# A change to a kernel

A Trainium2 kernel in Tile for eight cores. Each change is traced through the code before it is run; then its result is given, and at the end why.

## The inputs

From the reference program:

~~~python
D_MODEL = 1024
BATCH = 1
SEQ = 256
DEPTH = 2
CTX_LEN = 256
GRID_W = 64
MIX_WIDTH = D_MODEL
ATTN_HEAD_DIM = 64
ATTN_HEADS = MIX_WIDTH // (2 * ATTN_HEAD_DIM)
ATTN_KV_HEADS = ATTN_HEADS // 4
ATTN_GROUP = ATTN_HEADS // ATTN_KV_HEADS
ATTN_WIDTH = ATTN_HEADS * ATTN_HEAD_DIM
KV_WIDTH = ATTN_KV_HEADS * ATTN_HEAD_DIM
WINDOW = 128
BLOCK = 128
ROPE_BASE = 10000.0
RET_HEADS = 4
RET_WIDTH = MIX_WIDTH - ATTN_WIDTH
RET_V_DIM = RET_WIDTH // RET_HEADS
RET_QK_DIM = RET_V_DIM // 2
RET_QK_WIDTH = RET_HEADS * RET_QK_DIM
CHUNK = 128
IN_WIDTH = ATTN_WIDTH + 2 * KV_WIDTH + 2 * RET_QK_WIDTH + 2 * RET_WIDTH
D_FF = 256 * ((8 * D_MODEL // 3 + 255) // 256)
FFN_RESIDUAL = 0.5
N_MOD = 9
RMS_EPS = 1e-6
GN_EPS = 1e-5
NEG_INF = -1e30
kernel_name = 'hybrid_swa_retention_macaron_dit'
_drawn_inputs = setup_float32
def setup_float32(seed: int = 0) -> dict:
    key = jax.random.key(0)
    ks = jax.random.split(key, 18)
    nrm = jax.random.normal
    f32 = jnp.float32
    base_logit = jnp.log(2.0 ** (5.0 + jnp.arange(RET_HEADS, dtype=f32)) - 1.0)
    return {
        'x': nrm(ks[0], (BATCH, SEQ, D_MODEL), f32),
        'c': nrm(ks[1], (BATCH, D_MODEL), f32),
        'ctx': nrm(ks[2], (BATCH, CTX_LEN, D_MODEL), f32),
        'c_ctx': nrm(ks[3], (D_MODEL,), f32),
        'ada_w': nrm(ks[4], (DEPTH, D_MODEL, N_MOD * D_MODEL), f32) * (0.5 * D_MODEL ** -0.5),
        'ada_b': nrm(ks[5], (DEPTH, N_MOD * D_MODEL), f32) * 0.01,
        'norm_pre': 1.0 + 0.05 * nrm(ks[6], (DEPTH, 3, D_MODEL), f32),
        'norm_post': 1.0 + 0.05 * nrm(ks[7], (DEPTH, 3, D_MODEL), f32),
        'ffn1_wi': nrm(ks[8], (DEPTH, D_MODEL, 2 * D_FF), f32) * D_MODEL ** -0.5,
        'ffn1_wo': nrm(ks[9], (DEPTH, D_FF, D_MODEL), f32) * D_FF ** -0.5,
        'ffn2_wi': nrm(ks[10], (DEPTH, D_MODEL, 2 * D_FF), f32) * D_MODEL ** -0.5,
        'ffn2_wo': nrm(ks[11], (DEPTH, D_FF, D_MODEL), f32) * D_FF ** -0.5,
        'w_in': nrm(ks[12], (DEPTH, D_MODEL, IN_WIDTH), f32) * D_MODEL ** -0.5,
        'w_out': nrm(ks[13], (DEPTH, MIX_WIDTH, D_MODEL), f32) * MIX_WIDTH ** -0.5,
        'attn_sink': 0.5 * nrm(ks[14], (DEPTH, ATTN_HEADS), f32),
        'ret_decay_fwd': base_logit + 0.05 * nrm(ks[15], (DEPTH, RET_HEADS), f32),
        'ret_decay_bwd': base_logit + 0.05 * nrm(ks[16], (DEPTH, RET_HEADS), f32),
        'ret_gn': 1.0 + 0.05 * nrm(ks[17], (DEPTH, RET_WIDTH), f32),
    }
def setup_float32(seed=0):
    import zlib
    import numpy as np
    out = dict(_drawn_inputs(seed))
    spreads = {}
    factors = {}
    for name, (base, spread) in spreads.items():
        noise = np.random.default_rng([zlib.crc32(name.encode()), seed]).standard_normal(out[name].shape)
        drawn = base * np.exp(spread * noise) if base else spread * noise
        out[name] = jnp.asarray(drawn.astype(out[name].dtype))
    for name, factor in factors.items():
        out[name] = (out[name] * factor).astype(out[name].dtype)
    return out
def setup_inputs():
    return {k: jnp.asarray(v).astype(jnp.bfloat16) for k, v in setup_float32(0).items()}
~~~

## The kernel

This version passes the check below.

~~~python
import numpy as np
from math import inf
import concourse.bass as bass
from concourse import mybir
BF = mybir.dt.bfloat16
F32 = mybir.dt.float32
ALU = mybir.AluOpType
ACT = mybir.ActivationFunctionType
AX = mybir.AxisListType
G = [list(range(8))]
SH = ("core_a", "core_b", "hbm")
D = 1024
FF = 2816
FS = FF // 8
NPS, NST = 5, 3
FT = [(0, 128), (128, 128), (256, 96)]
class Plan:
    def __init__(self, slots):
        self.free = {"P": 0.0, "A": 0.0, "D": 0.0, "C": 0.0, "N": 0.0}
        self.slots = {k: [0.0] * n for k, n in slots.items()}
        self.held = {}
        self.ev = {}
        self.tasks = []
        self.n = 0
    def add(self, gen, rank=0):
        self.tasks.append([gen, None, rank, self.n])
        self.n += 1
        self.step(self.tasks[-1], None)
    def step(self, t, val):
        try:
            t[1] = t[0].send(val)
        except StopIteration:
            self.tasks.remove(t)
    def rel(self, key, time):
        kind, i = self.held.pop(key)
        self.slots[kind][i] = time
    def run(self):
        while self.tasks:
            best = None
            for t in self.tasks:
                r = t[1]
                if r[0] == "W":
                    if r[1] in self.ev:
                        best = (-1, 0, 0, 0, t, None)
                        break
                    continue
                e, cost, ready = r[:3]
                prio = r[3] if len(r) > 3 else 0
                start = max(ready, self.free[e])
                for kind, key in (r[4] if len(r) > 4 else ()):
                    start = max(start, min(self.slots[kind]))
                if start == inf:
                    continue
                b = (start, prio, t[2], t[3], t)
                if best is None or b[:4] < best[:4]:
                    best = b
            assert best is not None, [(t[1], t[3]) for t in self.tasks]
            t = best[4]
            r = t[1]
            if r[0] == "W":
                self.step(t, self.ev[r[1]])
                continue
            end = best[0] + r[1]
            self.free[r[0]] = end
            for kind, key in (r[4] if len(r) > 4 else ()):
                i = self.slots[kind].index(min(self.slots[kind]))
                self.slots[kind][i] = inf
                self.held[key] = (kind, i)
            self.step(t, end)
def input_shard_spec():
    return {
        "ffn1_wo": (None, SH, None),
        "ffn2_wo": (None, SH, None),
    }
def _tables():
    import ml_dtypes
    bf = ml_dtypes.bfloat16
    t = np.arange(256)
    nf = 16
    inv = (10000.0 ** (-np.arange(nf, dtype=np.float32) / nf)).astype(np.float32)
    invr = (10000.0 ** (-np.linspace(0.0, 1.0, 32, dtype=np.float32))).astype(np.float32)
    cos = np.zeros((128, 256), np.float32)
    sin = np.zeros((128, 256), np.float32)
    perm = np.zeros((128, 128), np.float32)
    for d in range(64):
        j = d % 32
        pos = (t // 64) if d < 32 else (t % 64)
        a = pos.astype(np.float32) * inv[j % 16]
        cos[d] = np.cos(a)
        sin[d] = np.sin(a) * (-1.0 if j < 16 else 1.0)
        perm[d ^ 16, d] = 1.0
        a = t.astype(np.float32) * invr[j]
        cos[64 + d] = np.cos(a)
        sin[64 + d] = np.sin(a) * (-1.0 if d < 32 else 1.0)
        perm[64 + (d ^ 32), 64 + d] = 1.0
    q = np.arange(128)
    m0 = np.where(q[None, :] > q[:, None], -1e30, 0.0)
    m1 = np.where(q[:, None] > q[None, :], -1e30, 0.0)
    cb = np.concatenate([np.eye(128), perm, np.full((128, 128), 1.0 / 1024),
                         np.full((128, 128), 1.0 / 128), m0, m1, np.eye(128) - 1.0 / 128], axis=1).astype(bf)
    cf = np.concatenate([cos, sin], axis=1).astype(np.float32)
    return cb, cf
def kernel(tc, ins, outs):
    nc = tc.nc
    V, S, PE, PL, SP = nc.vector, nc.scalar, nc.tensor, nc.gpsimd, nc.sync
    out = outs[0]
    from contextlib import ExitStack
    with ExitStack() as es:
        es.enter_context(nc.allow_low_precision(reason="bf16 storage of fp32-accumulated values"))
        es.enter_context(nc.allow_non_contiguous_dma(reason="small vectors"))
        cp = es.enter_context(tc.sbuf_pool(name="const", bufs=1))
        wp = es.enter_context(tc.sbuf_pool(name="wts", bufs=1))
        xp = es.enter_context(tc.sbuf_pool(name="xch", bufs=1))
        sp = es.enter_context(tc.sbuf_pool(name="work", bufs=3))
        pp = es.enter_context(tc.psum_pool(name="ps", bufs=NPS))
        pst = es.enter_context(tc.psum_pool(name="pst", bufs=NST))
        S.preload_act_table_set("natural_log_exp_and_others")
        pid = SP.partition_id()
        pid2 = pid // 2
        pid4 = pid // 4
        pidx = pid + 1 - (pid % 2) * 2
        cb_np, cf_np = _tables()
        cbd = nc.inline_tensor(cb_np, name="cb_tab")
        cfd = nc.inline_tensor(cf_np, name="cf_tab")
        recv = [xp.tile([128, 8, 128], BF, name=f"recv{s}") for s in range(4)]
        uall = [xp.tile([128, 8, 128], BF, name=f"uall{s}") for s in range(4)]
        ypb = [xp.tile([128, 8, 128], BF, name=f"ypb{s}") for s in range(4)]
        ub = [xp.tile([128, 128], BF, name=f"ub{s}") for s in range(4)]
        ma = [xp.tile([128, 8, 4], F32, name="ma0"), xp.tile([128, 8, 14], F32, name="ma1"),
              xp.tile([128, 8, 18], F32, name="ma2")]
        ml = [xp.tile([128, 4], F32, name="ml0"), xp.tile([128, 14], F32, name="ml1"),
              xp.tile([128, 18], F32, name="ml2")]
        oall = [xp.tile([16, 8, D], BF, name=f"oall{s}") for s in range(2)]
        osb = [xp.tile([16, D], BF, name=f"osb{s}") for s in range(2)]
        vec = cp.tile([112, 128], BF, name="vec")
        S.dma_start(out=vec[96:104, :], in_=ins["c"].rearrange("o (k p) -> (o k) p", p=128))
        S.dma_start(out=vec[104:112, :], in_=ins["c_ctx"].rearrange("(k p) -> k p", p=128))
        S.dma_start(out=vec[0:48, :], in_=ins["norm_pre"].rearrange("l i (k p) -> (l i k) p", p=128))
        S.dma_start(out=vec[48:96, :], in_=ins["norm_post"].rearrange("l i (k p) -> (l i k) p", p=128))
        cb = cp.tile([128, 7, 128], BF, name="cb")
        S.dma_start(out=cb[:], in_=cbd[:].rearrange("p (a b) -> p a b", b=128))
        ident, perm, ones_d, ones_h = cb[:, 0, :], cb[:, 1, :], cb[:, 2, :], cb[:, 3, :]
        masks = [cb[:, 4, :], cb[:, 5, :]]
        cent = cb[:, 6, :]
        GRP = [(0, 0, 2), (0, 2048, 7), (1, 0, 9)]
        adab_t = [cp.tile([n, 128], BF, name=f"adab{g}") for g, (_, _, n) in enumerate(GRP)]
        arow = [0, 2, 9]
        adaw = {}
        W = {}
        flow = []
        def load(out, in_, depth=3):
            ins_ = SP.dma_start(out=out, in_=in_).ins
            if len(flow) >= depth:
                tc.add_manual_dep(ins_, flow[-depth].name, mybir.DependencyInfo(
                    mybir.DependencyClass.Sync, mybir.DependencyReason.DATA), reason="bounded load depth")
            flow.append(ins_)
        def load_ada(g):
            l, c0, n = GRP[g]
            if l not in adaw:
                adaw[l] = wp.tile([128, 8, 1152], BF, name=f"adaw{l}", tag="ada")
            o = 256 if g == 1 else 0
            src = ins["ada_w"][l].rearrange("(k p) n -> p k n", p=128)
            for k in range(0, 8, 2):
                load(out=adaw[l][:, k:k + 2, o:o + n * 128], in_=src[:, k:k + 2, bass.ds(pid * (n * 128) + c0, n * 128)])
            load(out=adab_t[g][:],
                 in_=ins["ada_b"][l, bass.ds(pid * (n * 128) + c0, n * 128)].rearrange("(j p) -> j p", p=128))
        def load_ffn(l, f):
            wi = wp.tile([128, 8, 2, FS], BF, name=f"wi{l}{f}", tag="wi", bufs=2)
            src = ins[f"ffn{f}_wi"][l].rearrange("(k p) (g n) -> p k g n", p=128, g=2)
            for kh in range(2):
                for g in range(2):
                    load(out=wi[:, kh * 4:kh * 4 + 4, g, :],
                         in_=src[:, kh * 4:kh * 4 + 4, g, bass.ds(pid * FS, FS)])
            wo = wp.tile([128, 3, D], BF, name=f"wo{l}{f}", tag="wo", bufs=2)
            for j, (o, n) in enumerate(FT):
                load(out=wo[0:n, j, :], in_=ins[f"ffn{f}_wo"][l][o:o + n, :])
            W[(l, f)] = (wi, wo)
        def load_mix(l):
            wm = wp.tile([128, 8, 8, 64], BF, name=f"wm{l}")
            src = ins["w_in"][l].rearrange("(k p) n -> p k n", p=128)
            offs = [pid * 64, pid2 * 64 + 768, pid4 * 64 + 512, pid2 * 64 + 1024,
                    pid4 * 64 + 640, pidx * 64 + 1280, pid * 64 + 1280, pid * 64 + 1792]
            for c, o in enumerate(offs):
                load(out=wm[:, :, c, :], in_=src[:, :, bass.ds(o, 64)])
            wo = wp.tile([128, D], BF, name=f"wmo{l}")
            load(out=wo[0:64, :], in_=ins["w_out"][l][bass.ds(pid * 64, 64), :])
            load(out=wo[64:128, :], in_=ins["w_out"][l][bass.ds(pid * 64 + 512, 64), :])
            W[(l, "m")] = (wm, wo)
        xin = cp.tile([64, D], BF, name="xin")
        for s in range(4):
            src = ins["x" if s < 2 else "ctx"][0]
            SP.dma_start(out=xin[s * 16:s * 16 + 16, :], in_=src[bass.ds(pid * 16 + (s % 2) * 128, 16), :])
        load_ada(0)
        load_ffn(0, 1)
        load_ada(1)
        cf = cp.tile([128, 2, 256], F32, name="cf")
        SP.dma_start(out=cf[:], in_=cfd[:].rearrange("p (a b) -> p a b", b=256))
        rd = cp.tile([128, 4], BF, name="rd")
        sk = cp.tile([128, 2], BF, name="sk")
        gn = cp.tile([128, 2], BF, name="gn")
        load_mix(0)
        for l in range(2):
            for j, nm in enumerate(("ret_decay_fwd", "ret_decay_bwd")):
                SP.dma_start(out=rd[:, 2 * l + j:2 * l + j + 1],
                             in_=ins[nm][l:l + 1, bass.ds(pid2, 1)].partition_broadcast(128)[:, 0, :])
            SP.dma_start(out=sk[:, l:l + 1], in_=ins["attn_sink"][l:l + 1, bass.ds(pid, 1)].partition_broadcast(128)[:, 0, :])
            SP.dma_start(out=gn[64:128, l:l + 1], in_=ins["ret_gn"][l, bass.ds(pid * 64, 64)].unsqueeze(1))
        load_ffn(0, 2)
        load_ada(2)
        load_ffn(1, 1)
        load_mix(1)
        load_ffn(1, 2)
        NSEM = 48
        cc = es.enter_context(tc.collective(
            replica_groups=G, sems=NSEM,
            shared_outs=[t[:] for t in (*recv, *uall, *ma, *oall)]))
        semi = iter(cc.sems)
        def gather(dst, src):
            rv = next(semi)
            n = cc.remote_dma_broadcast_einops(dst[:], src, remote_sem=rv, repeat="R p f -> S p R f")
            cc.wait_inc(rv, n, acquire=[dst[:]])
        def a2a(s):
            rv = next(semi)
            n = cc.remote_dma_broadcast_einops(recv[s][:], ypb[s][:], remote_sem=rv, rearrange="R p S f -> S p R f")
            cc.wait_inc(rv, n, acquire=[recv[s][:]])
        ET = mybir.EngineType
        es.enter_context(tc.manual_schedule(engines={ET.PE, ET.Activation, ET.DVE, ET.Pool}))
        plan = Plan({"ps": NPS, "st": NST})
        X, Y1 = 0.2, 0.13
        def Dc(n):
            return 0.07 + n / 960
        def Ac(n):
            return 0.1 + n / 1250
        def Pc(n):
            return n * 0.066
        eps6 = cp.tile([128, 1], F32, name="eps6")
        V.memset(eps6[:], 1e-6)
        eps5 = cp.tile([128, 1], F32, name="eps5")
        V.memset(eps5[:], 1e-5)
        iot = cp.tile([128, 256], F32, name="iot")
        PL.iota(iot[:], pattern=[[1, 256]], base=0, channel_multiplier=-1, allow_small_or_imprecise_dtypes=True)
        vt = cp.tile([128, 112], F32, name="vt")
        pv = pp.tile([128, 112], BF, name="pv", tag="ps")
        PE.transpose(pv[:], vec[:], ident[0:112, 0:112])
        V.tensor_copy(out=vt[:], in_=pv[:])
        npre, npost = vt[:, 0:48], vt[:, 48:96]
        ct = cp.tile([128, 8, 2], BF, name="ct")
        th = sp.tile([128, 16], F32, name="th")
        S.activation(th[:], vt[:, 96:112], ACT.Exp, scale=-1.0)
        V.tensor_scalar(th[:], th[:], 1.0, None, ALU.add)
        V.reciprocal(th[:], th[:])
        V.tensor_tensor(ct[:].rearrange("p k s -> p s k"), vt[:, 96:112].rearrange("p (s k) -> p s k", s=2),
                        th[:].rearrange("p (s k) -> p s k", s=2), ALU.mult)
        hp = cp.tile([128, 4, 8, 16], F32, name="h")
        pt = pp.tile([128, 8, 64], BF, name="pt", tag="ps")
        for k in range(8):
            PE.transpose(pt[:, k, :], xin[:, k * 128:(k + 1) * 128], ident[0:64, 0:64])
        V.tensor_copy(out=hp[:], in_=pt[:].rearrange("p k (s t) -> p s k t", s=4))
        h = [hp[:, s] for s in range(4)]
        MODV = {}
        MOD = {}
        abt = cp.tile([128, 18], F32, name="abt")
        def mod_in(l, i):
            A = cp.tile([128, 2, 8], F32, name=f"A{l}{i}")
            o = l * 24 + i * 8
            V.scalar_tensor_tensor(A[:], MODV[(l, 3 * i + 1)], 1.0,
                                   npre[:, o:o + 8].unsqueeze(1).to_broadcast([128, 2, 8]), ALU.add, ALU.mult)
            MOD[(l, i, "A")] = A
            MOD[(l, i, "B")] = MODV[(l, 3 * i)]
        def mod_out(l, i):
            GP = cp.tile([128, 2, 8], F32, name=f"GP{l}{i}")
            o = l * 24 + i * 8
            V.scalar_tensor_tensor(GP[:], MODV[(l, 3 * i + 2)], 1.0 if i == 1 else 0.5,
                                   npost[:, o:o + 8].unsqueeze(1).to_broadcast([128, 2, 8]), ALU.mult, ALU.mult)
            MOD[(l, i, "G")] = GP
        def ada(g, t0):
            l, c0, n = GRP[g]
            if g == 2:
                e = yield ("W", ("kv", 0, 1))
                t0 = e + 6
            o = 256 if g == 1 else 0
            a0 = arow[g]
            e = yield ("P", .07, t0, 3, [("st", f"pa{g}")])
            pa = pst.tile([128, 16], BF, name="pa", tag="st")
            PE.transpose(pa[:, 0:n], adab_t[g][:], ident[0:n, 0:n])
            e = yield ("D", .1, e + X, 1)
            V.tensor_copy(out=abt[:, a0:a0 + n], in_=pa[:, 0:n])
            plan.rel(f"pa{g}", e)
            pm = None
            for j in range(n):
                e = yield ("P", .5, t0, 3, [("st", f"pm{g}")] if j == 0 else [])
                if j == 0:
                    pm = pst.tile([128, n, 2], F32, name="pm", tag="st")
                for k in range(8):
                    PE.matmul(pm[:, j, :], lhsT=adaw[l][:, k, o + j * 128:o + j * 128 + 128], rhs=ct[:, k, :],
                              start=(k == 0), stop=(k == 7))
            e = yield ("D", .1, e + X)
            V.tensor_tensor(ml[g][:].rearrange("p (n s) -> p n s", s=2), pm[:],
                            abt[:, a0:a0 + n].unsqueeze(2).to_broadcast([128, n, 2]), ALU.add)
            plan.rel(f"pm{g}", e)
            e = yield ("C", .2, e + X)
            gather(ma[g], ml[g][:])
            e = yield ("N", 0, e + 1.8)
            v = ma[g][:].rearrange("p r n -> p (r n)").rearrange("p (m k s) -> p m s k", k=8, s=2)
            for m in range(n):
                MODV[(l, c0 // 1024 + m)] = v[:, m]
            todo = [[("i", 0, 0)], [("o", 0, 0), ("i", 0, 1), ("o", 0, 1), ("i", 0, 2), ("o", 0, 2)],
                    [("i", 1, 0), ("o", 1, 0), ("i", 1, 1), ("o", 1, 1), ("i", 1, 2), ("o", 1, 2)]][g]
            for kd, ll, i in todo:
                e = yield ("D", .1, e)
                (mod_in if kd == "i" else mod_out)(ll, i)
                plan.ev[(kd, ll, i)] = e
        def bc(ap):
            return ap.unsqueeze(2).to_broadcast([128, 8, 16])
        def rstd(src, e, key, t, g, e0):
            sq = sp.tile([128, 8, 16], BF, name="sq", bufs=4)
            e = yield ("A", Ac(128), e)
            S.activation(sq[:], src, ACT.Square)
            et = yield ("D", Dc(128), e0)
            V.tensor_tensor(t[:], src, g, ALU.mult)
            if key[0] == "y":
                plan.rel(key, et)
            e = yield ("P", .2, e + X, 0, [("st", "s" + key)])
            ps = pst.tile([128, 16], F32, name="stat", tag="st")
            for k in range(8):
                PE.matmul(ps[:], lhsT=ones_d, rhs=sq[:, k, :], start=(k == 0), stop=(k == 7))
            r = sp.tile([128, 16], F32, name="rstd", bufs=4)
            e = yield ("A", .16, e + X)
            S.activation(r[:], ps[:], ACT.Ln, bias=eps6[:])
            plan.rel("s" + key, e)
            e = yield ("A", .11, e + Y1)
            S.activation(r[:], r[:], ACT.Exp, scale=-0.5)
            return r[:].unsqueeze(1).to_broadcast([128, 8, 16]), e, et
        def pre(l, i, s, e):
            e0 = yield ("W", ("i", l, i))
            e = max(e, e0 + Y1)
            t = sp.tile([128, 8, 16], F32, name="t2", bufs=4)
            r, e1, e = yield from rstd(h[s], e + X, f"h{s}", t, bc(MOD[(l, i, "A")][:, s // 2]), e + Y1)
            e = yield ("D", Dc(128), max(e1 + X, e + Y1))
            V.tensor_tensor(t[:], t[:], r, ALU.mult)
            e = yield ("D", Dc(128), e + Y1)
            V.tensor_tensor(ub[s][:].rearrange("p (k t) -> p k t", k=8), t[:], bc(MOD[(l, i, "B")][:, s // 2]), ALU.add)
            e = yield ("C", .75, e + X)
            gather(uall[s], ub[s][:])
            return e + 1.2
        def post(l, i, s, e):
            e0 = yield ("W", ("o", l, i))
            e = max(e, e0 + Y1)
            e = yield ("P", Pc(8), e, 0, [("st", f"y{s}")])
            y = pst.tile([128, 8, 16], F32, name="y", tag="st")
            for r in range(8):
                PE.matmul(y[:], lhsT=ident, rhs=recv[s][:, r, :], start=(r == 0), stop=(r == 7))
            t = sp.tile([128, 8, 16], F32, name="t1", bufs=4)
            ey = e
            r, e1, e = yield from rstd(y[:], e + X, f"y{s}", t, bc(MOD[(l, i, "G")][:, s // 2]), ey + X)
            e = yield ("D", Dc(128), max(e1 + X, e + Y1))
            V.tensor_tensor(t[:], t[:], r, ALU.mult)
            e = yield ("D", Dc(128), e + Y1)
            V.tensor_tensor(h[s], h[s], t[:], ALU.add)
            return e
        def uv(s):
            return uall[s][:].rearrange("p r (k t) -> p k r t", k=8)
        def project_out(s, rows, e):
            yv = ypb[s][:].rearrange("p r (k t) -> p k r t", k=8)
            ends = []
            for mm in range(2):
                e1 = yield ("P", Pc(4 * len(rows)), e, 1, [("ps", f"yp{s}{mm}")])
                ps = pp.tile([128, 4, 128], F32, name="yps", tag="ps")
                for m2 in range(4):
                    m = mm * 4 + m2
                    for j, (w, rh) in enumerate(rows):
                        PE.matmul(ps[:, m2, :], lhsT=w[:, m * 128:(m + 1) * 128], rhs=rh,
                                  start=(j == 0), stop=(j == len(rows) - 1))
                o, i = yv[:, mm * 4:mm * 4 + 4], ps[:].rearrange("p k (r t) -> p k r t", r=8)
                if mm == 0:
                    e2 = yield ("D", Dc(512), e1 + X)
                    V.tensor_copy(out=o, in_=i)
                else:
                    e2 = yield ("A", Ac(512), e1 + X)
                    S.copy(o, i)
                plan.rel(f"yp{s}{mm}", e2)
                ends.append(e2)
            e = yield ("C", .75, max(ends) + X)
            a2a(s)
            return e + 1.2
        def ffn_in(l, f, s, e):
            wi, wo = W[(l, f)]
            u = uv(s)
            rows = []
            pes = []
            for gi, tiles in enumerate(((0, 1), (2,))):
                n = FT[tiles[0]][1]
                nt = len(tiles)
                ps = None
                for ti, j in enumerate(tiles):
                    e1 = yield ("P", Pc(16), e, 2, [("ps", f"ab{s}{gi}")] if ti == 0 else [])
                    if ti == 0:
                        ps = pp.tile([128, 2, nt, 128], F32, name="abps", tag="ps")
                    for gg in range(2):
                        o = FT[j][0]
                        for k in range(8):
                            PE.matmul(ps[0:n, gg, ti, :].rearrange("p (r t) -> p r t", r=8), lhsT=wi[:, k, gg, o:o + n],
                                      rhs=u[:, k], start=(k == 0), stop=(k == 7))
                pes.append((ps, n, nt, tiles, e1, gi))
            done = e
            for ps, n, nt, tiles, e1, gi in pes:
                tt = sp.tile([128, nt, 128], F32, name=f"tt{nt}")
                g = sp.tile([128, nt, 128], BF, name=f"g{nt}")
                N = nt * 128
                e2 = yield ("A", Ac(N), e1 + X)
                S.activation(tt[0:n], ps[0:n, 0], ACT.Exp, scale=-1.0)
                e2 = yield ("A", Ac(N), e2 + Y1)
                S.activation(tt[0:n], tt[0:n], ACT.Ln, bias=1.0)
                e2 = yield ("A", Ac(N), e2 + Y1)
                S.activation(tt[0:n], tt[0:n], ACT.Exp, scale=-1.0)
                e2 = yield ("D", Dc(N), e2 + X)
                V.tensor_tensor(tt[0:n], tt[0:n], ps[0:n, 0], ALU.mult)
                e2 = yield ("D", Dc(N), e2 + Y1)
                V.tensor_tensor(g[0:n], tt[0:n], ps[0:n, 1], ALU.mult)
                plan.rel(f"ab{s}{gi}", e2)
                done = max(done, e2)
                for ti, j in enumerate(tiles):
                    rows.append((wo[0:n, j, :], g[0:n, ti, :]))
            return rows, done + X
        lg = cp.tile([128, 4], F32, name="lg")
        nsk = cp.tile([128, 2], F32, name="nsk")
        skf = cp.tile([128, 2], F32, name="skf")
        gnf = cp.tile([128, 2], F32, name="gnf")
        DT = {}
        def tables(t0):
            e = yield ("N", 0, t0)
            la = sp.tile([128, 4], F32, name="la")
            rdf = sp.tile([128, 4], F32, name="rdf")
            e = yield ("D", .2, e, 3)
            V.tensor_copy(out=rdf[:], in_=rd[:])
            V.tensor_scalar(la[:], rdf[:], -1.0, None, ALU.mult)
            V.tensor_tensor(la[:], la[:], rdf[:], ALU.min)
            e = yield ("A", .3, e + X, 3)
            S.activation(la[:], la[:], ACT.Exp)
            S.activation(la[:], la[:], ACT.Ln, bias=1.0)
            e = yield ("D", .6, e + X, 3)
            V.tensor_scalar(rdf[:], rdf[:], 0.0, None, ALU.min)
            V.tensor_tensor(lg[:], rdf[:], la[:], ALU.subtract)
            V.tensor_scalar(nsk[:], sk[:], -1.0, None, ALU.mult)
            V.tensor_copy(out=skf[:], in_=sk[:])
            V.tensor_copy(out=gnf[64:128], in_=gn[64:128])
            yield from decay(0, e)
            e = yield ("W", ("kv", 0, 1))
            yield from decay(1, e)
        def decay(l, e):
            dt_ = cp.tile([128, 4, 256], BF, name=f"dt{l}")
            DT[l] = dt_
            lf, lb = lg[:, 2 * l:2 * l + 1], lg[:, 2 * l + 1:2 * l + 2]
            nlb = cp.tile([128, 1], F32, name=f"nlb{l}")
            e = yield ("D", .1, e + Y1, 3)
            V.tensor_scalar(nlb[:], lb, -1.0, None, ALU.mult)
            for lt in range(2):
                bf_ = cp.tile([128, 1], F32, name=f"bf{l}{lt}")
                bb_ = cp.tile([128, 1], F32, name=f"bb{l}{lt}")
                e = yield ("D", .2, e + Y1, 3)
                V.tensor_scalar(bf_[:], lf, float(256 - 128 * lt), None, ALU.mult)
                V.tensor_scalar(bb_[:], lb, float(256 + 128 * lt), None, ALU.mult)
                a = sp.tile([128, 256], F32, name="da")
                b = sp.tile([128, 256], F32, name="db")
                e = yield ("A", Ac(256), e + X, 3)
                S.activation(a[:], iot[:], ACT.Exp, scale=lf, bias=bf_[:])
                e = yield ("A", Ac(256), e, 3)
                S.activation(b[:], iot[:], ACT.Exp, scale=nlb[:], bias=bb_[:])
                e = yield ("D", Dc(256), e + X, 3)
                V.tensor_tensor(a[:], a[:], b[:], ALU.add)
                e = yield ("D", Dc(256), e + Y1, 3)
                V.tensor_scalar(dt_[:, 2 + lt, :], a[:], 0.125, None, ALU.mult)
            for st in range(2):
                a = sp.tile([128, 256], F32, name="da")
                b = sp.tile([128, 256], F32, name="db")
                e = yield ("D", .2, e + Y1, 3)
                V.tensor_scalar(a[:], iot[:], float(-128 * st), 0.0, ALU.add, ALU.min)
                e = yield ("D", .2, e + Y1, 3)
                V.tensor_scalar(a[:], a[:], nlb[:], None, ALU.mult)
                e = yield ("D", .2, e + Y1, 3)
                V.tensor_scalar(b[:], iot[:], float(-128 * st), 0.0, ALU.add, ALU.max)
                e = yield ("D", Dc(256), e + Y1, 3)
                V.scalar_tensor_tensor(a[:], b[:], lf, a[:], ALU.mult, ALU.add)
                e = yield ("A", Ac(256), e + X, 3)
                S.activation(a[:], a[:], ACT.Exp)
                e = yield ("D", Dc(256), e + X, 3)
                V.tensor_scalar(dt_[:, st, :], a[:], 0.125, None, ALU.mult)
            plan.ev[("dt", l)] = e
        hh = slice(64, 128)
        MX = [{"QK": xp.tile([128, 2, 512], BF, name=f"QK{l}"), "V": xp.tile([128, 4, 192], BF, name=f"Vs{l}"),
               "g": xp.tile([128, 512], F32, name=f"sg{l}")} for l in range(2)]
        def gates(l, s, ps, e):
            sg = MX[l]["g"]
            c = slice(s * 128, s * 128 + 128)
            e = yield ("A", Ac(128), e + X)
            S.activation(sg[hh, c], ps[hh, 3, :], ACT.Exp, scale=-1.0)
            e = yield ("A", Ac(128), e + Y1)
            S.activation(sg[hh, c], sg[hh, c], ACT.Ln, bias=1.0)
            e = yield ("A", Ac(128), e + Y1)
            S.activation(sg[hh, c], sg[hh, c], ACT.Exp, scale=-1.0)
            e = yield ("D", Dc(128), e + X)
            V.scalar_tensor_tensor(sg[hh, c], sg[hh, c], gnf[hh, l:l + 1], ps[hh, 3, :], ALU.mult, ALU.mult)
            plan.rel(f"pj{s}", e)
        def proj(l, s, e):
            wm, _ = W[(l, "m")]
            wmf = wm[:].rearrange("p k c n -> p k (c n)")
            u = uv(s)
            full = s < 2 or l == 0
            c = slice(s * 128, s * 128 + 128)
            ends = []
            ps = None
            for t, c0 in enumerate((0, 128, 256, 384)):
                if t == 0 and not full:
                    continue
                e1 = yield ("P", Pc(8), e, 2, [("ps", f"pj{s}")] if ps is None else [])
                if ps is None:
                    ps = pp.tile([128, 4, 128], F32, name="pj", tag="ps")
                for k in range(8):
                    PE.matmul(ps[:, t, :].rearrange("p (r t) -> p r t", r=8), lhsT=wmf[:, k, c0:c0 + 128], rhs=u[:, k],
                              start=(k == 0), stop=(k == 7))
            QK, Vs = MX[l]["QK"], MX[l]["V"]
            if s < 2:
                qb = sp.tile([128, 2, 128], BF, name="qb")
                e = yield ("A", Ac(256), e1 + X)
                S.copy(qb[:], ps[:, 0:2, :])
            vt_ = sp.tile([128, 2, 128], BF, name="vtt")
            e2 = yield ("D", Dc(256), e1 + X)
            V.tensor_copy(out=vt_[:], in_=ps[:, 2:4, :])
            if s < 2:
                e = yield ("P", .15, e + X, 0, [("ps", f"pw{s}")])
                pw = pp.tile([128, 2, 128], F32, name="pw", tag="ps")
                PE.matmul(pw[:], lhsT=perm, rhs=qb[:], start=True, stop=True)
                t1 = sp.tile([128, 2, 128], F32, name="ra")
                t2 = sp.tile([128, 2, 128], F32, name="rb")
                yield ("D", Dc(256), e1 + X)
                V.tensor_tensor(t1[:], ps[:, 0:2, :], cf[:, 0:1, c].to_broadcast([128, 2, 128]), ALU.mult)
            e3 = yield ("P", .15, e2 + X, 0, [("ps", f"pvv{s}")])
            pv_ = pp.tile([128, 192], BF, name="pvv", tag="ps")
            PE.transpose(pv_[:, 0:128], vt_[:, 0, :], ident)
            PE.transpose(pv_[:, 128:192], vt_[0:64, 1, :], ident[0:64, 0:64])
            if s < 2:
                e = yield ("D", Dc(256), e + X)
                V.tensor_tensor(t2[:], pw[:], cf[:, 1:2, c].to_broadcast([128, 2, 128]), ALU.mult)
                plan.rel(f"pw{s}", e)
                e = yield ("D", Dc(256), e + Y1)
                V.tensor_tensor(QK[:, :, c], t1[:], t2[:], ALU.add)
            elif full:
                e = yield ("D", Dc(256), e1 + X)
                V.tensor_copy(out=QK[:, :, c], in_=ps[:, 0:2, :])
            else:
                e = yield ("D", Dc(128), e1 + X)
                V.tensor_copy(out=QK[:, 1, c], in_=ps[:, 1, :])
            e4 = yield ("A", Ac(192), e3 + X)
            S.copy(Vs[:, s, :], pv_[:])
            plan.rel(f"pvv{s}", e4)
            plan.ev[("kv", l, s)] = max(e, e4) + X
            if full:
                plan.add(gates(l, s, ps, e1), rank=l * 3 + 1)
            else:
                plan.rel(f"pj{s}", max(e, e4))
        def retn(l, s, e, mixT):
            QK, Vs, sg = MX[l]["QK"], MX[l]["V"], MX[l]["g"]
            c = slice(s * 128, s * 128 + 128)
            st0, nst = (0, 4) if s < 2 else (2, 2)
            k0 = st0 * 128
            e = yield ("P", Pc(nst), e, 0, [("ps", f"sr{s}")])
            sr = pp.tile([128, nst, 128], F32, name="sr", tag="ps")
            for st in range(nst):
                PE.matmul(sr[:, st, :], lhsT=QK[64:128, 1, k0 + st * 128:k0 + st * 128 + 128], rhs=QK[64:128, 0, c],
                          start=True, stop=True)
            q0 = (s % 2) * 128
            SD = sp.tile([128, 4, 128], BF, name="SD")
            e0 = yield ("W", ("dt", l))
            e = yield ("D", Dc(nst * 128), max(e + X, e0 + Y1))
            V.tensor_tensor(SD[:, 0:nst, :], sr[:], DT[l][:, 0:nst, q0:q0 + 128], ALU.mult)
            plan.rel(f"sr{s}", e)
            e = yield ("P", Pc(nst), e + X, 0, [("ps", f"Y{s}")])
            Y = pp.tile([128, 128], F32, name="Y", tag="ps")
            for st in range(nst):
                PE.matmul(Y[:], lhsT=Vs[:, st0 + st, 64:192], rhs=SD[:, st, :], start=(st == 0), stop=(st == nst - 1))
            yb = sp.tile([128, 128], BF, name="yb")
            e = yield ("A", Ac(128), e + X)
            S.copy(yb[:], Y[:])
            plan.rel(f"Y{s}", e)
            e = yield ("P", Pc(1), e + X, 0, [("ps", f"dd{s}")])
            dd = pp.tile([128, 128], F32, name="dd", tag="ps")
            PE.matmul(dd[:], lhsT=cent, rhs=yb[:], start=True, stop=True)
            ds = sp.tile([128, 128], BF, name="dsq")
            e = yield ("A", Ac(128), e + X)
            S.activation(ds[:], dd[:], ACT.Square)
            e = yield ("P", Pc(1), e + X, 0, [("ps", f"pq{s}")])
            pq = pp.tile([128, 128], F32, name="gv", tag="ps")
            PE.matmul(pq[:], lhsT=ones_h, rhs=ds[:], start=True, stop=True)
            rs = sp.tile([128, 128], F32, name="rs")
            e = yield ("A", Ac(128), e + X)
            S.activation(rs[hh], pq[hh], ACT.Ln, bias=eps5[hh])
            plan.rel(f"pq{s}", e)
            e = yield ("A", Ac(128), e + Y1)
            S.activation(rs[hh], rs[hh], ACT.Exp, scale=-0.5)
            e = yield ("D", Dc(128), e + X)
            V.tensor_tensor(rs[hh], rs[hh], dd[hh], ALU.mult)
            plan.rel(f"dd{s}", e)
            e = yield ("D", Dc(128), e + Y1)
            V.tensor_tensor(mixT[hh, :], rs[hh], sg[hh, c], ALU.mult)
            plan.ev[("ret", l, s)] = e + X
        def mix(l, s, e):
            _, wmo = W[(l, "m")]
            for s2 in (range(4) if s < 2 else (2, 3)):
                e0 = yield ("W", ("kv", l, s2))
                e = max(e, e0)
            QK, Vs = MX[l]["QK"], MX[l]["V"]
            c = slice(s * 128, s * 128 + 128)
            st0, nst = (0, 4) if s < 2 else (2, 2)
            k0, nk = st0 * 128, nst * 128
            mixT = sp.tile([128, 128], BF, name="mixT")
            ek = e
            e = yield ("P", Pc(nst + 1), ek, 0, [("ps", f"sc{s}")])
            sc = pp.tile([128, nk], F32, name="sc", tag="ps")
            PE.matmul(sc[:], lhsT=QK[0:64, 0, c], rhs=QK[0:64, 1, k0:k0 + nk], start=True, stop=(s >= 2))
            if s < 2:
                m0 = 128 if s == 0 else 0
                PE.matmul(sc[:, m0:m0 + 128], lhsT=ident, rhs=masks[s], start=False, stop=True)
            plan.add(retn(l, s, ek, mixT), rank=l * 3 + 1)
            mx = sp.tile([128, 4], F32, name="mx")
            e = yield ("D", Dc(nk), e + X)
            V.tensor_reduce(out=mx[:, 0:1], in_=sc[:], axis=AX.X, op=ALU.max)
            e = yield ("D", .13, e + Y1)
            V.tensor_scalar(mx[:, 1:2], mx[:, 0:1], -0.125, nsk[:, l:l + 1], ALU.mult, ALU.min)
            P = sp.tile([128, 512], BF, name="P")
            es_ = yield ("A", .19, e + X)
            S.activation(mx[:, 3:4], skf[:, l:l + 1], ACT.Exp, bias=mx[:, 1:2])
            e = yield ("A", Ac(nk) + .1, e + X)
            S.activation(P[:, 0:nk], sc[:], ACT.Exp, scale=0.125, bias=mx[:, 1:2], accum_out=mx[:, 2:3])
            plan.rel(f"sc{s}", e)
            e = yield ("D", .07, e + X)
            V.tensor_tensor(mx[:, 2:3], mx[:, 2:3], mx[:, 3:4], ALU.add)
            e = yield ("D", .07, e + Y1)
            V.reciprocal(mx[:, 2:3], mx[:, 2:3])
            dg = sp.tile([128, 128], BF, name="dg")
            e = yield ("D", .12, e + Y1)
            V.tensor_scalar(dg[:], ident, mx[:, 2:3], None, ALU.mult)
            e = yield ("P", Pc(nst), e + X, 0, [("ps", f"PT{s}")])
            PT = pp.tile([128, nst, 128], F32, name="PT", tag="ps")
            for st in range(nst):
                PE.matmul(PT[:, st, :], lhsT=P[:, st * 128:(st + 1) * 128], rhs=dg[:], start=True, stop=True)
            PTs = sp.tile([128, 4, 128], BF, name="PTs")
            e = yield ("A", Ac(nk), e + X)
            S.copy(PTs[:, 0:nst, :], PT[:])
            plan.rel(f"PT{s}", e)
            e = yield ("P", Pc(nst), e + X, 0, [("ps", f"O{s}")])
            O = pp.tile([64, 128], F32, name="O", tag="ps")
            for st in range(nst):
                PE.matmul(O[:], lhsT=Vs[:, st0 + st, 0:64], rhs=PTs[:, st, :], start=(st == 0), stop=(st == nst - 1))
            e = yield ("D", Dc(128), e + X)
            V.tensor_copy(out=mixT[0:64, :], in_=O[:])
            plan.rel(f"O{s}", e)
            e0 = yield ("W", ("ret", l, s))
            return [(wmo[:], mixT[:])], max(e0, e + X)
        def finish_out(s, e):
            hb = sp.tile([128, 8, 16], BF, name="hb")
            e = yield ("D", Dc(128), e + Y1)
            V.tensor_copy(out=hb[:], in_=h[s])
            e = yield ("P", .5, e + X, 0, [("ps", f"po{s}")])
            po = pp.tile([16, 8, 128], BF, name="po", tag="ps")
            for k in range(8):
                PE.transpose(po[:, k, :], hb[:, k, :], ident)
            e = yield ("D", .6, e + X)
            V.tensor_copy(out=osb[s][:], in_=po[:].rearrange("p k n -> p (k n)"))
            plan.rel(f"po{s}", e)
            e = yield ("C", .75, e + X)
            gather(oall[s], osb[s][:])
            SP.dma_start(out=out[0][s * 128:(s + 1) * 128, :].rearrange("(r t) d -> t r d", r=8), in_=oall[s][:])
        def stream(s):
            e = yield from pre(0, 0, s, 0)
            for l in range(2):
                rows, e = yield from ffn_in(l, 1, s, e)
                e = yield from project_out(s, rows, e)
                e = yield from post(l, 0, s, e)
                e = yield from pre(l, 1, s, e)
                yield from proj(l, s, e)
                if l == 1 and s >= 2:
                    return
                rows, e = yield from mix(l, s, e)
                e = yield from project_out(s, rows, e)
                e = yield from post(l, 1, s, e)
                e = yield from pre(l, 2, s, e)
                rows, e = yield from ffn_in(l, 2, s, e)
                e = yield from project_out(s, rows, e)
                e = yield from post(l, 2, s, e)
                if l == 0:
                    e = yield from pre(1, 0, s, e)
            yield from finish_out(s, e)
        plan.add(ada(0, 0.0))
        for rank, s in enumerate((2, 3, 0, 1)):
            plan.add(stream(s), rank)
        plan.add(ada(1, 8.0), 9)
        plan.add(tables(12.0), 9)
        plan.add(ada(2, 30.0), 9)
        plan.run()
        print('PLAN', plan.free)
~~~

## The check

Each version is built for the chip and then run in the instruction-level simulator with its race detector on. The run must end, and the outputs must be finite and agree with the reference within bounds. A version can fail by a data race, a semaphore race, a deadlock, NaN or inf, wrong values, a read of memory that it has not written, or a refusal by the build. The simulator fills memory that was never written with NaN and refuses most reads of bytes that still belong to an earlier tile. Tile gives a tile its slot at its first write; tiles of one tag take their slots in the order in which the code first writes them, while other ready work may be reordered; a deadlock over slots is found when the kernel is built. The race detector takes semaphore waits and drains, with what follows from them, as order. Queue order serves between TensorE's matmuls and transposes, except in the row-tile case below; on another engine it does not order a compute instruction's write after an earlier compute instruction's read, whatever the distance. It also counts as data races, when nothing orders them, two engines on one PSUM bank and 32-partition quadrant, reads included; two matmuls from different row tiles of one tiling mode into one bank and quadrant; and two Pool instructions in which different Q7 cores both read or both write the same 16 partitions, the cores being counted from each operand's start partition. A wait on an engine's compute instruction covers its earlier compute instructions. Most reads of SBUF or PSUM bytes last written under another tensor's name are refused, padding included.

## Change 1, to the kernel above

~~~diff
--- before.py
+++ after.py
@@ -126,12 +126,10 @@
         uall = [xp.tile([128, 8, 128], BF, name=f"uall{s}") for s in range(4)]
         ypb = [xp.tile([128, 8, 128], BF, name=f"ypb{s}") for s in range(4)]
         ub = [xp.tile([128, 128], BF, name=f"ub{s}") for s in range(4)]
-        ma = [xp.tile([128, 8, 4], F32, name="ma0"), xp.tile([128, 8, 14], F32, name="ma1"),
-              xp.tile([128, 8, 18], F32, name="ma2")]
-        ml = [xp.tile([128, 4], F32, name="ml0"), xp.tile([128, 14], F32, name="ml1"),
-              xp.tile([128, 18], F32, name="ml2")]
-        oall = [xp.tile([16, 8, D], BF, name=f"oall{s}") for s in range(2)]
-        osb = [xp.tile([16, D], BF, name=f"osb{s}") for s in range(2)]
+        ma = [xp.tile([128, 8, 4], F32, name="ma0"), xp.tile([128, 8, 6], F32, name="ma1"), xp.tile([128, 8, 8], F32, name="ma2"),
+              xp.tile([128, 8, 18], F32, name="ma3")]
+        ml = [xp.tile([128, 4], F32, name="ml0"), xp.tile([128, 6], F32, name="ml1"), xp.tile([128, 8], F32, name="ml2"),
+              xp.tile([128, 18], F32, name="ml3")]
         vec = cp.tile([112, 128], BF, name="vec")
         S.dma_start(out=vec[96:104, :], in_=ins["c"].rearrange("o (k p) -> (o k) p", p=128))
         S.dma_start(out=vec[104:112, :], in_=ins["c_ctx"].rearrange("(k p) -> k p", p=128))
@@ -142,9 +140,10 @@
         ident, perm, ones_d, ones_h = cb[:, 0, :], cb[:, 1, :], cb[:, 2, :], cb[:, 3, :]
         masks = [cb[:, 4, :], cb[:, 5, :]]
         cent = cb[:, 6, :]
-        GRP = [(0, 0, 2), (0, 2048, 7), (1, 0, 9)]
+        GRP = [(0, 0, 2), (0, 2048, 3), (0, 5120, 4), (1, 0, 9)]
+        acol = [0, 256, 640, 0]
         adab_t = [cp.tile([n, 128], BF, name=f"adab{g}") for g, (_, _, n) in enumerate(GRP)]
-        arow = [0, 2, 9]
+        arow = [0, 2, 5, 9]
         adaw = {}
         W = {}
         flow = []
@@ -157,8 +156,8 @@
         def load_ada(g):
             l, c0, n = GRP[g]
             if l not in adaw:
-                adaw[l] = wp.tile([128, 8, 1152], BF, name=f"adaw{l}", tag="ada")
-            o = 256 if g == 1 else 0
+                adaw[l] = wp.tile([128, 8, 1152], BF, name=f"adaw{l}", tag="ada", bufs=2)
+            o = acol[g]
             src = ins["ada_w"][l].rearrange("(k p) n -> p k n", p=128)
             for k in range(0, 8, 2):
                 load(out=adaw[l][:, k:k + 2, o:o + n * 128], in_=src[:, k:k + 2, bass.ds(pid * (n * 128) + c0, n * 128)])
@@ -186,34 +185,35 @@
             load(out=wo[0:64, :], in_=ins["w_out"][l][bass.ds(pid * 64, 64), :])
             load(out=wo[64:128, :], in_=ins["w_out"][l][bass.ds(pid * 64 + 512, 64), :])
             W[(l, "m")] = (wm, wo)
+        load_ada(0)
         xin = cp.tile([64, D], BF, name="xin")
         for s in range(4):
             src = ins["x" if s < 2 else "ctx"][0]
             SP.dma_start(out=xin[s * 16:s * 16 + 16, :], in_=src[bass.ds(pid * 16 + (s % 2) * 128, 16), :])
-        load_ada(0)
         load_ffn(0, 1)
         load_ada(1)
+        load_mix(0)
         cf = cp.tile([128, 2, 256], F32, name="cf")
-        SP.dma_start(out=cf[:], in_=cfd[:].rearrange("p (a b) -> p a b", b=256))
+        load(cf[:], cfd[:].rearrange("p (a b) -> p a b", b=256))
         rd = cp.tile([128, 4], BF, name="rd")
         sk = cp.tile([128, 2], BF, name="sk")
         gn = cp.tile([128, 2], BF, name="gn")
-        load_mix(0)
         for l in range(2):
             for j, nm in enumerate(("ret_decay_fwd", "ret_decay_bwd")):
                 SP.dma_start(out=rd[:, 2 * l + j:2 * l + j + 1],
                              in_=ins[nm][l:l + 1, bass.ds(pid2, 1)].partition_broadcast(128)[:, 0, :])
             SP.dma_start(out=sk[:, l:l + 1], in_=ins["attn_sink"][l:l + 1, bass.ds(pid, 1)].partition_broadcast(128)[:, 0, :])
             SP.dma_start(out=gn[64:128, l:l + 1], in_=ins["ret_gn"][l, bass.ds(pid * 64, 64)].unsqueeze(1))
+        load_ada(2)
         load_ffn(0, 2)
-        load_ada(2)
+        load_ada(3)
         load_ffn(1, 1)
         load_mix(1)
         load_ffn(1, 2)
-        NSEM = 48
+        NSEM = 49
         cc = es.enter_context(tc.collective(
             replica_groups=G, sems=NSEM,
-            shared_outs=[t[:] for t in (*recv, *uall, *ma, *oall)]))
+            shared_outs=[t[:] for t in (*recv, *uall, *ma)]))
         semi = iter(cc.sems)
         def gather(dst, src):
             rv = next(semi)
@@ -275,10 +275,10 @@
             MOD[(l, i, "G")] = GP
         def ada(g, t0):
             l, c0, n = GRP[g]
-            if g == 2:
+            if g == 3:
                 e = yield ("W", ("kv", 0, 1))
                 t0 = e + 6
-            o = 256 if g == 1 else 0
+            o = acol[g]
             a0 = arow[g]
             e = yield ("P", .07, t0, 3, [("st", f"pa{g}")])
             pa = pst.tile([128, 16], BF, name="pa", tag="st")
@@ -304,7 +304,7 @@
             v = ma[g][:].rearrange("p r n -> p (r n)").rearrange("p (m k s) -> p m s k", k=8, s=2)
             for m in range(n):
                 MODV[(l, c0 // 1024 + m)] = v[:, m]
-            todo = [[("i", 0, 0)], [("o", 0, 0), ("i", 0, 1), ("o", 0, 1), ("i", 0, 2), ("o", 0, 2)],
+            todo = [[("i", 0, 0)], [("o", 0, 0), ("i", 0, 1)], [("o", 0, 1), ("i", 0, 2), ("o", 0, 2)],
                     [("i", 1, 0), ("o", 1, 0), ("i", 1, 1), ("o", 1, 1), ("i", 1, 2), ("o", 1, 2)]][g]
             for kd, ll, i in todo:
                 e = yield ("D", .1, e)
@@ -356,7 +356,8 @@
             e = yield ("D", Dc(128), max(e1 + X, e + Y1))
             V.tensor_tensor(t[:], t[:], r, ALU.mult)
             e = yield ("D", Dc(128), e + Y1)
-            V.tensor_tensor(h[s], h[s], t[:], ALU.add)
+            dst = ub[s][:].rearrange("p (k t) -> p k t", k=8) if (l, i) == (1, 2) else h[s]
+            V.tensor_tensor(dst, h[s], t[:], ALU.add)
             return e
         def uv(s):
             return uall[s][:].rearrange("p r (k t) -> p k r t", k=8)
@@ -657,19 +658,21 @@
             e0 = yield ("W", ("ret", l, s))
             return [(wmo[:], mixT[:])], max(e0, e + X)
         def finish_out(s, e):
-            hb = sp.tile([128, 8, 16], BF, name="hb")
-            e = yield ("D", Dc(128), e + Y1)
-            V.tensor_copy(out=hb[:], in_=h[s])
-            e = yield ("P", .5, e + X, 0, [("ps", f"po{s}")])
-            po = pp.tile([16, 8, 128], BF, name="po", tag="ps")
-            for k in range(8):
-                PE.transpose(po[:, k, :], hb[:, k, :], ident)
-            e = yield ("D", .6, e + X)
-            V.tensor_copy(out=osb[s][:], in_=po[:].rearrange("p k n -> p (k n)"))
-            plan.rel(f"po{s}", e)
             e = yield ("C", .75, e + X)
-            gather(oall[s], osb[s][:])
-            SP.dma_start(out=out[0][s * 128:(s + 1) * 128, :].rearrange("(r t) d -> t r d", r=8), in_=oall[s][:])
+            gather(uall[s], ub[s][:])
+            e += 1.2
+            u = uv(s)
+            ov = out[0][s * 128:(s + 1) * 128, :]
+            for hf in range(2):
+                e1 = yield ("P", .3, e, 0, [("ps", f"po{s}{hf}")])
+                po = pp.tile([128, 4, 128], BF, name="po", tag="ps")
+                for k in range(4):
+                    PE.transpose(po[:, k, :], u[:, hf * 4 + k], ident)
+                ob = sp.tile([128, 512], BF, name="ob", bufs=4)
+                e1 = yield ("D" if hf == 0 else "A", .6, e1 + X)
+                (V.tensor_copy if hf == 0 else S.copy)(ob[:], po[:].rearrange("p k n -> p (k n)"))
+                plan.rel(f"po{s}{hf}", e1)
+                (SP if hf == 0 else S).dma_start(out=ov[:, hf * 512:hf * 512 + 512], in_=ob[:])
         def stream(s):
             e = yield from pre(0, 0, s, 0)
             for l in range(2):
@@ -693,8 +696,9 @@
         plan.add(ada(0, 0.0))
         for rank, s in enumerate((2, 3, 0, 1)):
             plan.add(stream(s), rank)
-        plan.add(ada(1, 8.0), 9)
-        plan.add(tables(12.0), 9)
-        plan.add(ada(2, 30.0), 9)
+        plan.add(ada(1, 13.0), 9)
+        plan.add(tables(24.0), 9)
+        plan.add(ada(2, 26.0), 9)
+        plan.add(ada(3, 0.0), 9)
         plan.run()
         print('PLAN', plan.free)
~~~

### Trace

1. Hunks in order.
 - Exchange tiles: `ma`/`ml` go from three groups to four (4, 6, 8, 18 columns); `oall` and `osb` are removed.
 - `GRP` becomes `(0,0,2),(0,2048,3),(0,5120,4),(1,0,9)`; `acol` is new; `arow` is `[0,2,5,9]`.
 - `load_ada`: tag `ada` gets `bufs=2`, with offset `acol[g]`.
 - Load order: `load_ada(0)` now precedes `xin`, `load_mix(0)` precedes `cf`, `cf` goes through `load`, and `load_ada(2)` and `load_ada(3)` are placed around `load_ffn(0, 2)`.
 - `NSEM` is 49; `shared_outs` loses `oall`.
 - `ada`: the wait on `("kv", 0, 1)` moves to g == 3; `todo` is split in four.
 - `post`: for (1, 2) the sum goes to `ub[s]`.
 - `finish_out`: gathers `ub` into `uall`, makes two `po` banks and two `ob` tiles, and issues output DMAs from SP and S.

2. Group arithmetic. Eight cores at n blocks of 128 cover n·1024 columns. Group 0 covers 0..2047, group 1 covers 2048..5119, group 2 covers 5120..9215. The local columns are 0..255, 256..639 and 640..1151, exactly the 1152 of `adaw`. `abt` rows are 0..1, 2..4, 5..8 and 9..17, which fits 18. `ma` is 2n wide: 4, 6, 8, 18. All agree.

3. Does each `todo` entry find its `MODV`? `c0 // 1024` is 0, 2, 5, 0. Group 1 sets m = 2, 3, 4: `("o",0,0)` reads 2, and `("i",0,1)` reads 4 and 3. Group 2 sets 5..8: `("o",0,1)` reads 5, `("i",0,2)` reads 7 and 6, `("o",0,2)` reads 8. Group 3 sets 0..8 for l = 1. Flat index r·n + j splits as (m k), m·8 + k, with total 8n. No key is missing.

4. The bias transpose with n = 3 has an odd bf16 count. The Trainium skill on PSUM says such a transpose zeroes the half-word after its last element. That is `pa` column 3, while only `pa[:, 0:n]` is read. `pm` accumulates one j at a time; a later `start` in the bank clears bits, not finished data. Harmless.

5. Loads. `load(cf[:], cfd...)` passes `out, in_` positionally, matching `def load(out, in_, depth=3)`. The SP queue holds only loads and later output DMAs. `adaw1` now has its own slot. `wi11` still waits for `wi01`'s readers (all `ffn_in(0,1)`), and those need `wi01`, `wo01`, `xin` and `adaw0`/`adab`, all issued earlier. `load_ada(2)`, needed for `post(0, 1, s)`, is also ahead of `load_ffn(1, 1)`. No cycle forms.

6. Space. Added: 8·1152·2 = 18432 bytes for the second `ada` slot, plus `ob` 4·1024 = 4096 and 256 for the fourth `adab` tile. Removed: `oall` 2·16384, `osb` 2·2048, and `hb` 3·256. The total shrinks by over 14 KB, so no sum is needed.

7. Semaphores. Gathers from `pre`: streams 0 and 1 make six each, 2 and 3 make five each, 22 in all. `a2a`: 6+6+4+4 = 20. `ada`: four. Final: two. The sum is 48, and `NSEM` 49 leaves one spare; the old count was 47 of 48. `next(semi)` does not run out, and every exchange has its own semaphore.

8. `post` for (1, 2): can V overwrite `ub[s]` while the gather of `pre(1, 2, s)` still reads it? The write to `ub[s]` names the same tile as that gather's source, the relation each successive `pre` already has, and Tile tracks write-after-read on tiles. The operands are `[128, 8, 16]` on all sides, fp32 inputs in SBUF and bf16 output, legal on VectorE. `h[s]` is not read again for s < 2. Rounding is the former `hb` rounding.

9. Can a remote final gather land in `uall[s]` while this core still reads it in `ffn_in(1, 2, s)`? The sender issues it after its `post(1, 2, s)`, which reads `recv[s]` behind `cc.wait_inc(rv, n, ...)` counting all senders. This core sends its `ypb[s]` only after both halves are evacuated from matmuls whose `g` came from every `u[:, k]` read. The chain through the all-to-all therefore orders the reads first on every core, and the mirror case is identical. Local transposes follow the acquire on `uall[s]`.

10. The transposes. `u = uv(s)` is `[128, k, r, t]`, so `u[:, hf * 4 + k]` is `[128, 8, 16]` with steps 128 and 1, while `po[:, k, :]` is `[128, 128]`. By `out = in.T @ identity`, the data is the stationary operand. Does a two-level free pattern of 128 columns serve there? The partition comes from dim 0 alone and the later dims are element steps, within the four-dimensional pattern the Trainium skill gives for an operand on its SBUF page. Whether the builder insists on a two-dimensional `in_` is not printed. The printed lines use such a view only as `rhs`, so this is a residual uncertainty, not a found fault.

11. Values. Output partition is r·16 + t, the row of token r·16 + t within the block; column is (hf·4+k)·128 + p, the feature layout of `hp`. The old store put `oall[t, r, d]` at row (r t), the same mapping. `po` is bf16 like its input, 4·128·2 = 1024 bytes, inside one bank, even count and aligned, so each element lands at its own place.

12. Evacuation. hf 0 is read by V and hf 1 by ACT, from two different `po` tiles, which have different banks while both are live. `ob` has four slots for four tiles, so no reuse occurs. The SP DMA waits on V's write; the S DMA sits after `S.copy` on one queue, which alone would not be order, but Tile supplies the semaphore for the `ob` dependence. The two DMAs write disjoint column halves of `out`.

13. The plan. `po{s}{hf}` takes a `ps` slot and releases it after the emitted copy; nothing is acquired while it is held. `pa`/`pm` take `st` slots without waiting for events while held, and `y` is released before its `s` slot is asked for. Two overlapping `ada` tasks can therefore not deadlock the three `st` slots. `ada(3, 0.0)` first yields the W entry, and `("kv", 0, 1)` is set by stream 1 in layer 0 `proj`, which needs only groups 0 and 1. Events `("o",0,1)` and `("dt",0)` are reached by time alone.

14. Weighing: no certain fault stands. The riskiest new access is the final remote gather into `uall[s]`, closed by the all-to-all wait in `post`. The three-dimensional `in_` to `PE.transpose` leaves a modest chance of a build refusal. The forecast is a pass.

Verdict before the run: it passes the check (chance of passing: 80 in 100).

### Result

The version was refused by the build.

~~~text
AssertionError: matmul: the stationary operand (lhsT) lowers to [[1024, 128], [128, 8], [1, 16]], which must be a [K, M] pattern with exactly one free dimension (got 3 dims including the partition dim); slice or rearrange lhsT so its free dims merge (the compiler back end: "RHS AP can only have one free dimension")
~~~

## Trying a fix

Step 10 of the trace left this open. The three-level pattern is the message's own: partition step 1024 over 128, then `[128, 8]` and `[1, 16]`, which is `u[:, hf * 4 + k]` out of `uv(s)`. The steps 128 and 1 cannot merge, since 16 elements of step 1 end short of 128. `PE.transpose` makes it `lhsT`, so one free dimension is demanded. The new line in `finish_out` set it off; the other `uv` views are `rhs`, and every other transpose input is one run. A repair can lay each k block out as 128 contiguous columns in (r, t) order first. Transposing `uall[s][:, r, :]` instead would put (k t) on the partitions and split the store, so a staging copy per half is the smaller change.

~~~diff
--- before.py
+++ after.py
@@ -665,8 +665,11 @@
             ov = out[0][s * 128:(s + 1) * 128, :]
             for hf in range(2):
-                e1 = yield ("P", .3, e, 0, [("ps", f"po{s}{hf}")])
+                uc = sp.tile([128, 4, 128], BF, name="uc", bufs=4)
+                e1 = yield ("D", Dc(512), e) if hf == 0 else ("A", Ac(512), e)
+                (V.tensor_copy if hf == 0 else S.copy)(uc[:].rearrange("p k (r t) -> p k r t", r=8), u[:, hf * 4:hf * 4 + 4])
+                e1 = yield ("P", .3, e1 + X, 0, [("ps", f"po{s}{hf}")])
                 po = pp.tile([128, 4, 128], BF, name="po", tag="ps")
                 for k in range(4):
-                    PE.transpose(po[:, k, :], u[:, hf * 4 + k], ident)
+                    PE.transpose(po[:, k, :], uc[:, k, :], ident)
                 ob = sp.tile([128, 512], BF, name="ob", bufs=4)
                 e1 = yield ("D" if hf == 0 else "A", .6, e1 + X)
~~~

Each stationary operand becomes `uc[:, k, :]`, 128 columns of step 1, with column r·16 + t as before, so rows and values stay. Four `uc` tiles fill four slots of 1024 bytes, well inside the 14 KB that the change freed. V and ACT now wait for the final gather, which was issued before them on every core, so no cycle arises. The copies have the four-dimensional shape of those in `project_out`. What remains is a fault behind the refusal, in the reordered loads or the reuse of `uall`. Chance of passing: 85 in 100.

The patched version passed the check.

The pass confirms that the build takes `uc[:, k, :]` and that the staged values reach the right rows and columns; the patched version was not run on a chip. The patch cures the fault for the check and keeps the gather of `ub` into `uall`. It gives up transposing straight from `uall`: each half now takes one more copy, on V or on ACT. The reordered loads and the new `ada` times passed only together with it.

## Why change 1 failed

The rule comes from the message: a stationary operand has one free dimension besides its partitions, and the data of `PE.transpose` is that operand. Before the change nothing broke it. The view from `uv(s)` served only the moving operand, in `ffn_in` and `proj`, and the output transposes read `hb[:, k, :]`, a tile that V had written on the sending core before its gather.

On a chip. The build refuses this version, so no program exists and nothing reaches a chip.

The trace in hindsight. Step 10 reached the exact line and wrote down the view that fails. It then leaned on the four-dimensional operand pattern of the Trainium skill's SBUF page, a general encoding for engine operands, which does not decide what the builder takes in the stationary slot. Having observed that the printed lines use this view "only as `rhs`", it called the matter a residual uncertainty.

The code offered the contrast: in the kernel before change 1 every `lhsT`, such as `wi[:, k, gg, o:o + n]`, `wmf[:, k, c0:c0 + 128]` and `Vs[:, st0 + st, 64:192]`, and every transposed input has one free run. The tile of `load_mix` is even merged first, by `wm[:].rearrange("p k c n -> p k (c n)")`. Step 14 then said that "no certain fault stands", which was false, and ranked the final gather above this operand. The patched version passed with that gather untouched.

To carry over. When a change turns a rearranged view into a transpose input or `lhsT`, work out its steps and check that the free dims merge into one. The same view serving as `rhs` proves nothing for the stationary operand.
